# A change to a kernel

A Trainium2 kernel in Tile. Each change is traced through the code before it is run; then its result is given, and at the end why.

## The inputs

From the reference program:

~~~python
D_MODEL = 1024
BATCH = 1
SEQ = 1024
DEPTH = 1
DEC_BATCH = 1
DEC_SEQ = 1024
PAST_LEN = 128
BRANCH_W = D_MODEL // 2
N_BRANCH = 4
CONV_W = 4
NORM_EPS = 1e-6
LRU_W = BRANCH_W
LRU_BLOCKS = 4
LRU_BLOCK_W = LRU_W // LRU_BLOCKS
LRU_C = 8.0
GLA_HEADS = 4
GLA_DK = BRANCH_W // 2 // GLA_HEADS
GLA_DV = BRANCH_W // GLA_HEADS
GLA_RANK = 16
GLA_TAU = 16.0
GLA_CHUNK = 64
DN_HEADS = 4
DN_DK = BRANCH_W // DN_HEADS
DN_DV = BRANCH_W // DN_HEADS
DN_CHUNK = 64
S5_GROUP_W = 16
S5_GROUPS = BRANCH_W // S5_GROUP_W
S5_STATE = 64
IN_WIDTHS = (
    LRU_W, LRU_W,
    GLA_HEADS * GLA_DK, GLA_HEADS * GLA_DK, GLA_HEADS * GLA_DV, BRANCH_W, 2 * GLA_RANK,
    3 * BRANCH_W, BRANCH_W, 4 * DN_HEADS,
    BRANCH_W, BRANCH_W,
)
D_IN = sum(IN_WIDTHS)
kernel_name = 'hybrid_bidir_rglru_gla_gdn_s5'
_first_inputs = setup_inputs
_narrow_inputs = setup_inputs
~~~

The reference program's inputs, by name, type and shape:

~~~text
x_prompt: float32 [1, 1024, 1024]
x_sample: float32 [1, 1024, 1024]
norm_g: float32 [1, 1024]
w_in: float32 [1, 1024, 5680]
lru_conv_w: float32 [1, 4, 512]
lru_conv_b: float32 [1, 512]
lru_w_a: float32 [1, 2, 4, 128, 128]
lru_b_a: float32 [1, 2, 512]
lru_w_x: float32 [1, 2, 4, 128, 128]
lru_b_x: float32 [1, 2, 512]
lru_lambda: float32 [1, 2, 512]
gla_w_up: float32 [1, 2, 16, 256]
gla_b_up: float32 [1, 2, 256]
gla_norm_g: float32 [1, 128]
dn_conv_w: float32 [1, 4, 1536]
dn_a_log: float32 [1, 2, 4]
dn_dt_bias: float32 [1, 2, 4]
dn_norm_g: float32 [1, 128]
s5_lambda_re: float32 [1, 2, 32, 64]
s5_lambda_im: float32 [1, 2, 32, 64]
s5_log_dt: float32 [1, 2, 32]
s5_b_re: float32 [1, 2, 32, 64, 16]
s5_b_im: float32 [1, 2, 32, 64, 16]
s5_c_re: float32 [1, 2, 32, 16, 64]
s5_c_im: float32 [1, 2, 32, 16, 64]
s5_d: float32 [1, 512]
s5_w_glu: float32 [1, 512, 512]
s5_b_glu: float32 [1, 512]
w_branch: float32 [1, 4, 512, 1024]
w_merge_gate: float32 [1, 4, 1024, 1024]
b_merge_gate: float32 [1, 4, 1024]
w_out: float32 [1, 1024, 1024]
final_norm_g: float32 [1024]
~~~

## The kernel

This version passes the check below. Parts that the changes do not touch are left out, as marked.

~~~python
from contextlib import ExitStack
import concourse.bass as bass
import concourse.tile as tile
from concourse import mybir
from concourse._compat import with_exitstack
F32 = mybir.dt.float32
F32R = mybir.dt.float32r
I32 = mybir.dt.int32
AF = mybir.ActivationFunctionType
ALU = mybir.AluOpType
AX = mybir.AxisListType
PSUM = bass.MemoryType.PSUM
DRAM = bass.MemoryType.DRAM
D = 1024
T = 1024
W = 512
NT = T // 128
EPS = 1e-6
BIG = 1e30
LRU_X, LRU_G = 0, 512
GLA_Q, GLA_K, GLA_V, GLA_G, GLA_LR = 1024, 1280, 1536, 2048, 2560
DN_QKV, DN_G, DN_BA = 2592, 4128, 4640
S5_U, S5_G = 4656, 5168
# ... lines 24 to 29 stand in the diff
    def pool(name, bufs=1, space=None, stack=ctx, side=None):
        kw = {} if space is None else {"space": space}
        if side:
# ... lines 33 to 46 stand in the diff
                    self.at = (line[0], i)
# ... lines 48 to 55 stand in the diff
    ps = {}
    def banks(stack, **nb):
        ps["pool"] = pool(nm("psp"), 1, PSUM, stack)
        ps["nb"] = nb
    def bank(tag):
        return ps["pool"].tile([128, 512], F32, tag=tag, bufs=ps["nb"][tag], name=nm(tag))
    def weave(*gens):
        live = [[(x[2:] or (0.0,))[0], (1.0 - (x[2:] or (0.0,))[0]) / x[0], x[1]] for x in gens]
# ... lines 64 to 72 stand in the diff
                          reason="program order")
    def mm(*a, **kw):
        PE.matmul(*a, **kw)
    def transpose(*a):
        PE.transpose(*a)
    def act(out, in_, func, **kw):
        return S.activation(out=out, in_=in_, func=func, **kw)
    def tt(eng, out, a, b, op):
        eng.tensor_tensor(out, a, b, op)
    def ts(eng, out, a, s1, s2, o1, o2=None):
        if o2 is None:
            eng.tensor_scalar(out, a, s1, None, o1)
        else:
            eng.tensor_scalar(out, a, s1, s2, o1, o2)
    def stt(out, a, s, b, o1, o2):
        V.scalar_tensor_tensor(out, a, s, b, o1, o2)
# ... lines 89 to 91 left out
    HALVES = (slice(0, 512), slice(512, 1024))
    def nm(p):
        cnt[0] += 1
        return f"{p}{cnt[0]}"
# ... lines 96 to 144 left out
        for _ in range(3):
# ... lines 146 to 151 left out
        return tc.high_priority(offset=n)
    def split_tile(pl, size, srcs, n, tag="w", rb=2, hb=2, to=None):
        raw = pl.tile([128, size], F32, tag=tag + "raw", bufs=rb, name=nm("raw"))
        if to:
            hi, lo = to
# ... lines 157 to 166 stand in the diff
        per = min(kt, size // m)
        out = []
        for q in range(0, kt, per):
            def srcs(raw, q=q):
                yield (raw[:, :per * m].rearrange("p (k c) -> p k c", k=per),
                       src[(k0 + q) * 128:(k0 + q + per) * 128, c0:c0 + m].rearrange("(k p) c -> p k c", p=128))
            hi, lo = split_tile(pl, size, srcs, per * m, "w", rb, hb)
            for k in range(per):
                out.append((hi[:, k * m:(k + 1) * m], lo[:, k * m:(k + 1) * m]))
# ... lines 176 to 185 stand in the diff
    def mm3(out, ws, xs):
        run(mm3_steps(out, ws, xs))
    def put_y(y, s, n, b):
        dma(ysp[s, n, b * 128:(b + 1) * 128], y)
    w_in = A["w_in"][0]
# ... lines 191 to 197 left out
    qkv_d = dr.tile([8, 4, 128, T], F32, name="qkv_d")
    gat_d = dr.tile([8, 128, T], F32, name="gat_d")
# ... lines 200 to 206 left out
    def make_xn(s, st, bufs=1):
        xp = pool(f"xp{s}", bufs, stack=st)
        ss = xp.tile([128, NT], F32, name=f"ss{s}")
        xn = [xnp.tile([128, 2, T], F32R, tag=f"xn{k}", name=f"xn{s}_{k}") for k in range(8)]
        def gen():
            for g in range(2):
# ... lines 213 to 219 left out
                ms = xp.tile([128, 4], F32, tag="ms", name=nm("ms"))
# ... lines 221 to 224 left out
                for k in range(8):
# ... lines 226 to 229 left out
                    act(xn[k][:, 0, c], p, AF.Copy, scale=norm_g[:, k:k + 1])
                    stt(xn[k][:, 1, c], p, norm_g[:, k:k + 1], xn[k][:, 0, c].bitcast(F32),
                        ALU.mult, ALU.subtract)
# ... lines 233 to 252 stand in the diff
                    mm(p[:, :256], a, b, start=(n == 0), stop=(n == 23))
                    n += 1
            with soon():
                evac(i, p[:, :256])
    def gate_steps(xn, wp, c0, out):
        def evac(hf, sl, p):
# ... lines 259 to 279 stand in the diff
        raw = pl_.tile([128, size], F32, tag="wraw", bufs=rb, name=nm("raw"))
        v = raw.rearrange("p (k c) -> p k c", k=8)
        for c0, n, col0 in ((0, 32, GLA_LR), (32, 16, DN_BA), (48, 16, DN_BA)):
# ... lines 283 to 291 left out
        for sl in HALVES:
            p = bank("pj")
            for k, w in enumerate(ws):
                if k:
                    mm(p[:48], w[:, 0:48], xn[k][:, 1, sl], start=False, stop=False)
                mm(p[:112], w, xn[k][:, 0, sl], start=(k == 0), stop=(k == 7))
                if k == 0:
                    mm(p[:48], w[:, 0:48], xn[k][:, 1, sl], start=False, stop=False)
# ... lines 300 to 306 stand in the diff
        pv = p[:, 0:384].rearrange("p (c x) -> p c x", c=8)
        z = pl.tile([128, 2, 2, 4, 8], F32, name=f"z{s}")
# ... lines 309 to 317 left out
        act(e, e, AF.Exp, scale=-1.0)
        lp = log1p_acc(pl, e, [128, 128], "z")
        lnb = pl.tile([128, 64], F32, name=f"lnb{s}")
        stt(lnb, zf[:, 0:64], 0.0, lp[:, 0:64], ALU.min, ALU.subtract)
# ... lines 322 to 327 stand in the diff
        gd = gf.rearrange("p (d x) -> p d x", d=2)
        ts(V, g[:, :, 0], gd, 196608.0, None, ALU.add)
        ts(V, g[:, :, 0], g[:, :, 0], 196608.0, None, ALU.subtract)
# ... lines 331 to 336 stand in the diff
        mm(pg[:, 64:128], t_lo, f2(g[:, 1]), start=True, stop=True)
        mm(pg[:, 128:256], ones, g.rearrange("p d x y -> p (d x y)"), start=True, stop=True)
        GG = pl.tile([128, 2, 2, 2, 32], F32, name=f"GG{s}")
        V.tensor_copy(GG.rearrange("p a d x y -> p (a d x y)"), pg[:, 0:256])
# ... lines 341 to 403 stand in the diff
            p = bank("cr")
            for c in range(4):
                transpose(p[:, c * 128:(c + 1) * 128], qs[:, g, c * 128:(c + 1) * 128], ident)
            i = act(LN[:, 0, g * 16:(g + 1) * 16].rearrange("p (r c) -> p r c", c=4),
                    p.rearrange("p (c r x) -> p r c x", c=4, x=32)[:, :, :, 0], AF.Ln, bias=eps_t)
        act(LN[:, 1], LN[:, 1], AF.Ln, bias=eps_t)
        last_ln[:] = [i]
    def dn_rows(s, pr, LN, pl):
        wt = lambda shape, tag: pl.tile(shape, F32, tag=tag, name=nm(tag))
# ... lines 413 to 450 left out
        pr.update(scl=scl, sch=sch, ex=ex)
# ... lines 452 to 455 left out
        wt = lambda shape, tag, bufs=None: pl.tile(shape, F32, tag=tag, name=nm(tag), bufs=bufs)
        slab = lambda: pl.tile([128, T], F32, tag="sl", bufs=8, name=nm("sl"))
# ... lines 458 to 519 left out
        of = lambda t_, b: t_[b * 64:b * 64 + 64, 0:256].rearrange("p (q x) -> p q x", q=4)
# ... lines 521 to 588 left out
        wt = lambda shape, tag, bufs=None: pl.tile(shape, F32, tag=tag, name=nm(tag), bufs=bufs)
        slab = lambda: pl.tile([128, T], F32, tag="sl", bufs=9, name=nm("sl"))
# ... lines 591 to 596 left out
        at, qd = [], []
# ... lines 598 to 615 left out
        for g4 in range(2):
# ... lines 617 to 625 left out
        X = []
# ... lines 627 to 684 left out
    def norm_out(pl, tag, ots, ng, sg, dst, sq, on, wait=1, wait2=0):
        wt = lambda shape, tag: pl.tile(shape, F32, tag=tag, name=nm(tag))
# ... lines 687 to 700 left out
        for g4 in range(2):
            p = bank(tag)
            for c in range(4):
                transpose(p[:, c * 128:(c + 1) * 128], on3[:, g4 * 4 + c], ident)
            sl = slice(g4 * 512, (g4 + 1) * 512)
            stt(y[:, sl], p, ng[:, 0:1], sg[:, sl], ALU.mult, ALU.mult)
# ... lines 707 to 788 stand in the diff
            for hf in range(2):
                sl = slice(hf * 512, (hf + 1) * 512)
                p = bank("gl")
# ... lines 792 to 821 left out
            for g4 in range(2):
                p = bank("gl")
                for c in range(4):
# ... lines 825 to 831 stand in the diff
                p = bank("gl")
# ... lines 833 to 841 left out
            for i in range(1, NT - 1):
                c = i if d == 0 else 7 - i
                cn = c + 1 if d == 0 else c - 1
                stt(Smd[:, cn], Smd[:, c], sm[:, 1, c:c + 1], Smd[:, cn], ALU.mult, ALU.add)
# ... lines 846 to 858 stand in the diff
            pz = [bank("gl").rearrange("p (c d n) -> p c d n", c=2, d=2) for h in range(2)]
            for j in range(2):
                cs = slice((c2 + j) * 128, (c2 + j + 1) * 128)
# ... lines 862 to 865 left out
            for h in range(2):
                sc = wt([128, 2, 128], f"sc{h}")
# ... lines 868 to 873 stand in the diff
                cs = slice(c * 128, (c + 1) * 128)
                o = slice(j * 128, (j + 1) * 128)
                use = [d for d in range(2) if (c > 0 if d == 0 else c < 7)]
                for n, d in enumerate(use):
                    for h in range(2):
                        mm(po[h][:, o], qd[d][hp[h], cs], Sm[d][hp[h], c], start=(n == 0), stop=False)
                for h in range(2):
# ... lines 881 to 887 stand in the diff
            for e in ends:
                run(e) if _ else next(e)
# ... lines 890 to 894 left out
    def cmul(ore, oim, are, aim, bre, bim, ta, tb, eng=V):
# ... lines 896 to 902 left out
    def s5_rot(rot, pl):
        for qd in range(NQ):
            gs = slice(qd * 4, qd * 4 + 4)
            E = pl.tile([128, 3, 4, 128], F32, tag="E", name=nm("E"))
            V.memset(E[:, 0, :, 0:1], 1.0)
            V.memset(E[:, 1, :, 0:1], 0.0)
            for lv in range(7):
                m = 1 << lv
                b0, b1 = bc(rot[:, 0, lv, gs], m), bc(rot[:, 1, lv, gs], m)
                e0, e1 = E[:, 0, :, 0:m], E[:, 1, :, 0:m]
                f0, f1 = E[:, 0, :, m:2 * m], E[:, 1, :, m:2 * m]
                tv = pl.tile([128, 4, 64], F32, tag="tm", name=nm("tm"))[:, :, 0:m]
                tv2 = pl.tile([128, 4, 64], F32, tag="tm2", name=nm("tm2"))[:, :, 0:m]
                if lv == 0:
                    for ri in range(2):
                        V.tensor_copy(E[:, ri, :, 1:2], rot[:, ri, 0, gs].unsqueeze(2))
                    continue
                tt(V, f0, e0, b0, ALU.mult)
                tt(V, tv, e1, b1, ALU.mult)
                tt(V, f0, f0, tv, ALU.subtract)
                tt(G, f1, e0, b1, ALU.mult)
                tt(G, tv2, e1, b0, ALU.mult)
                tt(G, f1, f1, tv2, ALU.add)
            G.tensor_copy(E[:, 2], bc(rot[:, 0, 7, gs], 128))
            G.memset(E[0:64, 2, :, 0:1], 0.0)
            G.memset(E[64:128, 2, :, 127:128], 0.0)
            yield
            dma(rot_d[qd], E)
    def s5_setup(pl, rot):
# ... lines 932 to 935 left out
        lre, lim = t32(), t32()
# ... lines 937 to 942 stand in the diff
        ldt = t32()
        for d in range(2):
            dma(ldt[d * 64:(d + 1) * 64], A["s5_log_dt"][0, d].partition_broadcast(64))
# ... lines 946 to 967 left out
        act(cs, r, AF.Sin, scale=0.5)
# ... lines 969 to 978 left out
        are, aim = pw[:, 0, 1], pw[:, 1, 1]
# ... lines 980 to 1000 left out
        for _ in range(3):
# ... lines 1002 to 1006 left out
        with ExitStack() as st:
# ... lines 1008 to 1018 left out
            cc = ep.tile([128, 2, 32, 16], F32, name="s5cc")
            for i, nme in enumerate(("s5_c_re", "s5_c_im")):
                p = bank("st")
                for b in range(4):
# ... lines 1023 to 1028 stand in the diff
            for ri in range(2):
                for t_ in range(8):
                    V.tensor_copy(pwo[0:64, 0, ri, :, t_], pw[0:64, ri, 7 - t_])
# ... lines 1032 to 1038 left out
            for qd in range(NQ):
                gs = slice(qd * 4, qd * 4 + 4)
                prod = {}
                for io, src in ((0, bb), (1, cc)):
# ... lines 1043 to 1057 left out
                    tt(eng, M[:, :, 1], M[:, :, 1], tq4, ALU.add)
                    if io == 1:
                        ts(eng, M[:, :, 1], M[:, :, 1], -1.0, None, ALU.mult)
# ... lines 1061 to 1066 stand in the diff
                    for g in range(4):
                        transpose(p[:, g * 128:(g + 1) * 128],
                                     Mi[:, g, ri].rearrange("p j t -> p (j t)"), ident)
                    S.copy(Ti[:, :, ri], p.rearrange("p (g n) -> p g n", g=4))
                dma(tin_d[qd], Ti)
                for ri in range(2):
                    V.tensor_copy(CA[0:64, ri, :, 8:15], Mo[0:64, :, ri, 0:7])
# ... lines 1074 to 1079 stand in the diff
                        mm(p[g * 32:g * 32 + 16, 0:240], bb[:, ri, qd * 4 + g],
                           CA[:, ri, g].rearrange("p l i -> p (l i)"), start=(ri == 0), stop=(ri == 1))
# ... lines 1082 to 1089 left out
    def s5_core(s, xn, wp, pl):
        wt = lambda shape, tag, bufs=None: pl.tile(shape, F32, tag=tag, name=nm(tag), bufs=bufs)
        def u_block(b):
# ... lines 1093 to 1109 stand in the diff
                for g in range(4):
                    mm(p[:, g * 128:(g + 1) * 128], tin[:, g, ri], uT[:, g], start=True, stop=True)
                pz.append(p.rearrange("p (g n) -> p g n", g=4))
            return uT, E, pz
        def scan(qd, uT, E, pz):
# ... lines 1115 to 1144 left out
        def tail(qd, uT, tk, tout, s0, s1):
# ... lines 1146 to 1153 left out
            act(zt[0][:, qd % 2 * 4:qd % 2 * 4 + 4], p.rearrange("p (g c) -> p g c", g=4), AF.Gelu_apprx_tanh)
            if qd % 2 == 1:
# ... lines 1156 to 1173 stand in the diff
                sg = fp.tile([128, 512], F32, tag=tag, bufs=2, name=nm("fg"))
                act(sg, p, AF.Sigmoid, bias=bmg[:, n, m:m + 1])
                dma(gs_d[s, n, m, :, sl], sg)
            yield from proj_steps(xn, wp, A["w_merge_gate"][0, n], m * 128, 128, ev)
            done.add((s, n, m))
# ... lines 1179 to 1205 left out
    def beside(gen, n, other):
        for i, _ in enumerate(gen):
            if i % n == n - 1:
                next(other, None)
            yield
        run(other)
# ... lines 1212 to 1215 left out
                sg = yp.tile([128, 512], F32, tag="sg", bufs=2, name=nm("sg"))
# ... lines 1217 to 1238 left out
                sg = yp.tile([128, 512], F32, tag="sg", bufs=2, name=nm("sg"))
# ... lines 1240 to 1243 left out
                    sg = yp.tile([128, 512], F32, tag="sg", bufs=2, name=nm("sg"))
# ... lines 1245 to 1266 left out
        for hf, sl in enumerate(HALVES):
# ... lines 1268 to 1318 left out
                        def srcs(raw, k=k, cs=cs):
                            yield raw, A["w_out"][0, k * 128:(k + 1) * 128, cs]
# ... lines 1321 to 1327 left out
                finish(0, 4)
# ... lines 1329 to 1342 stand in the diff
    wp = (pool("wp"), 512, 2, 4)
    ident = cp.tile([128, 128], F32, name="ident")
    G.memset(ident, 0.0)
    G.affine_select(out=ident, in_=ident, pattern=[[-1, 128]], compare_op=ALU.not_equal,
                    fill=1.0, base=0, channel_multiplier=1)
    norm_g = col(A["norm_g"][0], 8, "norm_g")
    with ExitStack() as st:
        banks(st, cr=8)
        xn, g = make_xn(0, st, 2)
        weave((2, g))
    def last_part(s, mg, me):
        xn = None
# ... lines 1355 to 1362 left out
    for s in range(nseq):
        if s:
            xn = last_part(s - 1, mg, me)
        with ExitStack() as br:
            fp = pool(f"fg{s}", 1, stack=br)
            bp = pool(f"bp{s}", 1, stack=br)
            with ExitStack() as st:
# ... lines 1370 to 1372 left out
                if s == 0:
                    with ExitStack() as st2:
                        sp = pool("small", 1, stack=st2)
                        ones = cp.tile([128, 128], F32, name="ones")
# ... lines 1377 to 1399 left out
                        dn_cw = cp.tile([128, 12, 4], F32, name="dn_cw")
# ... lines 1401 to 1406 left out
                        lru_cw = cp.tile([128, 4, 4], F32, name="lru_cw")
# ... lines 1408 to 1423 left out
                        sp8 = cp.tile([128, 8], F32, name="sp8")
# ... lines 1425 to 1433 left out
                        sp8n = cp.tile([128, 8], F32, name="sp8n")
                        ts(V, sp8n, sp8, -1.0, None, ALU.mult)
                        gla_bn = cp.tile([128, 2, 2], F32, name="gla_bn")
                        ts(V, gla_bn, gla_bu, -1.0, None, ALU.mult)
# ... lines 1438 to 1471 stand in the diff
        with ExitStack() as st:
            banks(st, pj=3, cr=1, r0=1, r1=1, ot=2)
            yp = pool(f"my{s}", 1, stack=st)
            with ExitStack() as s2:
                cpl = pool(f"dr{s}", 1, stack=s2)
                cor = chain(*(dn_core2(s, h, xn, pr, cpl) for h in range(4)))
                later = [(2, m) for m in range(7, 0, -1)]
# ... lines 1479 to 1487 left out
                steps = 96 + 96 + 3 * 64 + 16 * sum((s, n, m) not in done for n in (0, 1, 3) for m in range(8))
                each = 110
# ... lines 1490 to 1496 stand in the diff
        'lru_w_x', 'lru_b_x', 'lru_lambda', 'gla_w_up', 'gla_b_up', 'gla_norm_g', 'dn_conv_w',
# ... lines 1498 to 1519 left out
~~~

## The check

Each version is built for the chip and then run in the instruction-level simulator with its race detector on. The run must end, and the outputs must be finite and agree with the reference within bounds. A version can fail by a data race, a semaphore race, a deadlock, NaN or inf, wrong values, a read of memory that it has not written, or a refusal by the build. The simulator fills memory that was never written with NaN and refuses most reads of bytes that still belong to an earlier tile. Tile gives a tile its slot at its first write; tiles of one tag take their slots in the order in which the code first writes them, while other ready work may be reordered; a deadlock over slots is found when the kernel is built.

## Change 1, to the kernel above

~~~diff
--- before.py
+++ after.py
@@ -24,6 +24,96 @@
 G5 = 32
 TC = 8
 NQ = 8
+class Clock:
+    NEUTRAL = ("Copy", "Square", "Abs", "Relu", "Identity")
+    def __init__(self):
+        self.t = dict.fromkeys("PVSGD", 0.0)
+        self.ready, self.used, self.birth, self.slots, self.stored = {}, {}, {}, {}, {}
+        self.acc, self.behind, self.func = 0.0, 0, None
+    def new(self, key, bufs, name):
+        q = self.slots.setdefault(key, [])
+        if len(q) >= bufs:
+            self.birth[name] = self.used.get(q[-bufs], 0.0)
+        q.append(name)
+    @staticmethod
+    def free(ap):
+        n = 1
+        for _, k in ap.ap[1:]:
+            n *= k
+        return n
+    @staticmethod
+    def region(ap):
+        lo = hi = ap.offset
+        for st, k in ap.ap:
+            lo, hi = lo + min(0, st * (k - 1)), hi + max(0, st * (k - 1))
+        return lo, hi
+    def cost(self, eng, what, out, ins, kw):
+        n = max([self.free(x) for x in ins] + [self.free(out)])
+        if eng == "P":
+            n = self.free(ins[-1])
+            if what == "transpose":
+                return 109.0
+            if ins[0].dtype == F32R:
+                return n / 2.4 + 13.6
+            return 2 * max(n / 1.2 + 4, self.free(ins[0]) / 1.2 + 4)
+        if eng == "V":
+            if "scan" in what:
+                return 300 + 2.25 * n
+            return 90 + 1.15 * n
+        if eng == "G":
+            return 320 + 2.1 * n if what == "tensor_tensor" else 150 + n
+        f = kw.get("func")
+        f = getattr(f, "name", str(f)) if f is not None else "Copy"
+        table = 0.0
+        if f not in self.NEUTRAL and f != self.func:
+            self.func, table = f, 1280.0
+        return 200 + 0.84 * n + table
+    def op(self, eng, what, a, kw):
+        aps = [x for x in a if hasattr(x, "tensor")] + [x for k, x in kw.items() if k != "out" and hasattr(x, "tensor")]
+        out = kw["out"] if "out" in kw else aps.pop(0)
+        now, name = self.t["P"], out.tensor.name
+        r = max(self.birth.get(name, 0.0), self.ready.get(name, 0.0))
+        for x in aps:
+            r = max(r, self.ready.get(x.tensor.name, 0.0))
+        dur = self.cost(eng, what, out, aps, kw)
+        if eng == "P":
+            start = max(now, r)
+            self.t["P"] = start + dur
+            done = start + dur + 230
+        else:
+            done = max(r, self.t[eng], now) + dur + 130
+            self.t[eng] = max(self.t[eng], now) + dur
+        self.note(name, aps, done)
+    def note(self, name, aps, done):
+        if self.behind:
+            done = self.t["P"]
+        self.ready[name] = max(self.ready.get(name, 0.0), done)
+        for x in (name, *(x.tensor.name for x in aps)):
+            self.used[x] = max(self.used.get(x, 0.0), done)
+        if not self.behind:
+            self.acc = max(self.acc, done)
+    def move(self, out, src):
+        now = self.t["P"]
+        r = max(now, self.birth.get(out.tensor.name, 0.0))
+        if src.space == DRAM:
+            lo, hi = self.region(src)
+            for l2, h2, t in self.stored.get(src.tensor.name, ()):
+                if l2 <= hi and lo <= h2:
+                    r = max(r, t)
+        else:
+            r = max(r, self.ready.get(src.tensor.name, 0.0))
+        n = 4.0
+        for _, k in out.ap:
+            n *= k
+        done = max(r, self.t["D"]) + 2300 + n / 180
+        self.t["D"] = max(self.t["D"], now) + n / 180
+        if out.space == DRAM:
+            self.stored.setdefault(out.tensor.name, []).append((*self.region(out), done))
+            self.used[src.tensor.name] = max(self.used.get(src.tensor.name, 0.0), done)
+        else:
+            self.note(out.tensor.name, (), done)
+class At(float):
+    pass
 @with_exitstack
 def tile_hybrid_trunk(ctx: ExitStack, tc: tile.TileContext, A):
     nc = tc.nc
@@ -33,14 +123,23 @@
             kw["side"] = side
         if space is not DRAM:
             kw["reuse_waits"] = "tile"
-        return stack.enter_context(tc.tile_pool(name=name, bufs=bufs, **kw))
+        return Pool(stack.enter_context(tc.tile_pool(name=name, bufs=bufs, **kw)), bufs)
+    clk = Clock()
+    class Pool:
+        def __init__(self, p, bufs):
+            self.p, self.bufs = p, bufs
+        def tile(self, *a, **kw):
+            t = self.p.tile(*a, **kw)
+            clk.new((id(self), kw.get("tag") or kw.get("name")), kw.get("bufs") or self.bufs, t.tensor.name)
+            return t
     class Line:
-        def __init__(self, eng, on=True):
-            self.eng, self.on, self.at = eng, on, None
+        def __init__(self, eng, key, on=True):
+            self.eng, self.key, self.on, self.at = eng, key, on, None
         def __getattr__(self, name):
             f = getattr(self.eng, name)
             def call(*a, **kw):
                 i = f(*a, **kw)
+                clk.op(self.key, name, a, kw)
                 if line[0] and self.on:
                     if self.at and self.at[0] == line[0]:
                         after(i, self.at[1])
@@ -48,8 +147,10 @@
                 return i
             return call
     line = [0]
-    V, S, G, PE = Line(nc.vector, False), Line(nc.scalar, False), Line(nc.gpsimd, False), Line(nc.tensor)
-    dma = nc.sync.dma_start
+    V, S, G, PE = Line(nc.vector, "V", False), Line(nc.scalar, "S", False), Line(nc.gpsimd, "G", False), Line(nc.tensor, "P")
+    def dma(out, src):
+        clk.move(out, src)
+        return nc.sync.dma_start(out, src)
     cp = pool("const")
     dr = pool("dram", space=DRAM)
     xnp = pool("xnp")
@@ -64,9 +165,46 @@
         while live:
             e = min(live, key=lambda x: x[0])
             try:
-                e[0] += e[1] * (next(e[2]) or 1.0)
+                x = next(e[2])
+                e[0] += e[1] * (x if isinstance(x, (int, float)) and x and not isinstance(x, At) else 1.0)
             except StopIteration:
                 live.remove(e)
+    class Chain:
+        def __init__(self, gen):
+            self.gen, self.at, self.acc, self.dense, self.live = gen, 0.0, 0.0, False, True
+        def when(self):
+            return self.at() if callable(self.at) else self.at
+        def step(self):
+            clk.acc = 0.0
+            try:
+                x = next(self.gen)
+            except StopIteration:
+                self.live, x = False, "E"
+            self.acc = max(self.acc, clk.acc)
+            self.dense = x == "D"
+            if not self.dense:
+                self.at = x if isinstance(x, At) or callable(x) else self.acc
+                self.acc = 0.0
+    def mesh(chains, fill=None):
+        line[0] = nm("l")
+        chains, fill, holder = [Chain(g) for g in chains], fill and Chain(fill), None
+        while live := [x for x in chains if x.live]:
+            now = clk.t["P"]
+            small = [x for x in live if not x.dense and (w := x.when()) is not None and w <= now]
+            x = small[0] if small else holder
+            if x is None:
+                dense = [x for x in live if x.dense] or ([fill] if fill and fill.live else [])
+                if dense:
+                    x = holder = dense[0]
+                else:
+                    x = min((x for x in live if x.when() is not None), key=lambda x: x.when())
+            x.step()
+            if holder is x and not x.dense:
+                holder = None
+        while fill and holder is fill:
+            fill.step()
+            holder = fill if fill.dense else None
+        line[0] = 0
     def after(i, j):
         tc.add_manual_dep(i.ins, j.ins.name,
                           mybir.DependencyInfo(mybir.DependencyClass.NoSync, mybir.DependencyReason.DATA),
@@ -157,10 +295,12 @@
         else:
             hi = pl.tile([128, size], F32R, tag=tag + "hi", bufs=hb, name=nm("hi"))
             lo = pl.tile([128, size], F32R, tag=tag + "lo", bufs=hb, name=nm("lo"))
+        clk.behind += 1
         for view, src in srcs(raw):
             dma(view, src)
         S.copy(hi[:, :n], raw[:, :n])
         tt(G, lo[:, :n], raw[:, :n], hi[:, :n].bitcast(F32), ALU.subtract)
+        clk.behind -= 1
         return hi, lo
     def wcols(wp, src, k0, kt, c0, m):
         pl, size, rb, hb = wp
@@ -176,10 +316,10 @@
         return out
     def mm3_steps(out, ws, xs):
         for k, (wh, wl) in enumerate(ws):
+            yield "D"
             xh, xl = xs(k)
             for n, (a, b) in enumerate(((wh, xh), (wh, xl), (wl, xh))):
                 mm(out, a, b, start=(k == 0 and n == 0), stop=(k == len(ws) - 1 and n == 2))
-            yield
     def run(gen):
         for _ in gen:
             pass
@@ -233,20 +373,22 @@
                 yield
         return xn, gen()
     def proj_steps(xn, wp, src, c0, m, evac, tag="pj"):
+        yield "D"
         ws = wcols(wp, src, 0, 8, c0, m)
         for hf, sl in enumerate(HALVES):
             p = bank(tag)
             yield from mm3_steps(p[:m], ws, lambda k: (xn[k][:, 0, sl], xn[k][:, 1, sl]))
             with soon():
                 evac(hf, sl, p[:m])
-    def proj_cm(*a):
-        run(proj_steps(*a))
     def proj_tok(xn, wp, src, c0, toks, evac):
+        yield "D"
         ws = wcols(wp, src, 0, 8, c0, 256)
         for i, tsl in enumerate(toks):
             p = bank("pj")
             n = 0
             for k in range(8):
+                if k % 2 == 0:
+                    yield "D"
                 wh, wl = ws[k]
                 xh, xl = xn[k][:, 0, tsl], xn[k][:, 1, tsl]
                 for a, b in ((xh, wh), (xh, wl), (xl, wh)):
@@ -259,21 +401,20 @@
             act(out[:, sl], p, AF.Sigmoid)
             tt(V, out[:, sl], out[:, sl], p, ALU.mult)
         yield from proj_steps(xn, wp, w_in, c0, 128, evac)
-    def gate_block(*a):
-        run(gate_steps(*a))
     def conv_in(xn, wp, up, c0):
         V.memset(up[:, 0:2], 0.0)
         V.memset(up[:, T + 2:T + 3], 0.0)
         def evac(hf, sl, p):
             S.copy(up[:, 2 + hf * 512:2 + (hf + 1) * 512], p)
-        proj_cm(xn, wp, w_in, c0, 128, evac)
+        yield from proj_steps(xn, wp, w_in, c0, 128, evac)
     def conv(out, up, cw, bias=None):
+        n = out.shape[1]
         if bias is None:
-            ts(V, out, up[:, 0:T], cw[:, 0:1], None, ALU.mult)
+            ts(V, out, up[:, 0:n], cw[:, 0:1], None, ALU.mult)
         else:
-            ts(V, out, up[:, 0:T], cw[:, 0:1], bias, ALU.mult, ALU.add)
+            ts(V, out, up[:, 0:n], cw[:, 0:1], bias, ALU.mult, ALU.add)
         for j in range(1, 4):
-            stt(out, up[:, j:j + T], cw[:, j:j + 1], out, ALU.mult, ALU.add)
+            stt(out, up[:, j:j + n], cw[:, j:j + 1], out, ALU.mult, ALU.add)
     def misc(s, xn, wp, pl):
         t = pl.tile([48, T], F32, name=f"misc{s}")
         pl_, size, rb, hb = wp
@@ -300,7 +441,7 @@
             S.copy(t[:, sl], p[64:112])
             tt(V, t[:, sl], t[:, sl], p[:48], ALU.add)
         return t
-    def dn_prep(s, ms, pl):
+    def dn_prep(s, ms, pr, pl):
         p = bank("cr")
         for c in range(NT):
             transpose(p[:, c * 48:(c + 1) * 48], ms[:, c * 128:(c + 1) * 128], ident[0:48, 0:48])
@@ -322,6 +463,7 @@
         g = pl.tile([128, 2, 2, 32], F32, name=f"g{s}")
         gf = pl.tile([128, 64], F32, name=f"gf{s}")
         stt(gf, zf[:, 64:128], 0.0, lp[:, 64:128], ALU.max, ALU.add)
+        yield
         gv = gf.rearrange("p (x c) -> p x c", c=8)
         tt(V, gv, gv, bc(dn_ea, 8), ALU.mult)
         ts(V, gf, gf, -1.0, -256.0, ALU.mult, ALU.max)
@@ -331,6 +473,7 @@
         tt(V, g[:, :, 1], gd, g[:, :, 0], ALU.subtract)
         beta = cp.tile([128, 64], F32, tag="beta", name=f"beta{s}")
         act(beta, lnb, AF.Exp)
+        yield
         pg = bank("cr")
         f2 = lambda a: a.rearrange("p x y -> p (x y)")
         mm(pg[:, 0:64], t_up, f2(g[:, 0]), start=True, stop=True)
@@ -341,63 +484,66 @@
         dec = cp.tile([128, 2, 32], F32, tag="dec", name=f"dec{s}")
         tt(V, dec, GG[:, 1, :, 0], GG[:, 1, :, 1], ALU.add)
         act(dec, dec, AF.Exp)
-        return dict(G=GG, lnb=lnb.rearrange("p (d x) -> p d x", d=2), beta=beta, dec=dec.rearrange("p d x -> p (d x)"))
-    def dn_proj(s, xn, wp, pl, LN, rows, pr, ms, tp):
+        pr.update(G=GG, lnb=lnb.rearrange("p (d x) -> p d x", d=2), beta=beta, dec=dec.rearrange("p d x -> p (d x)"))
+    def dn_proj(s, xn, wp, pl, LN, pr, tp):
         wt = lambda shape, tag, bufs=2: pl.tile(shape, F32, tag=tag, name=nm(tag), bufs=bufs)
-        def first(h, i):
-            up = wt([128, T + 4], "dup")
-            conv_in(xn, wp, up, DN_QKV + i * 512 + h * 128)
-            cv = wt([128, T], "dcv")
-            conv(cv, up, dn_cw[:, i * 4 + h])
-            sg = wt([128, T], "dsg")
-            act(sg, cv, AF.Sigmoid)
-            tt(G, cv, cv, sg, ALU.mult)
-            return cv, sg
-        def second(h, i, cv, sg):
-            u = s * 4 + h
-            if i < 2:
-                dma(qkv_d[u, i], cv)
-            if i == 0:
-                act(sg, cv, AF.Square)
-                p = bank("sm")
-                rows = [slice(32 * (h % 2 * 2 + hf), 32 * (h % 2 * 2 + hf) + 1) for hf in range(2)]
-                for r, sl in zip(rows, HALVES):
-                    mm(p[r], ones[:, 0:1], sg[:, sl], start=True, stop=True)
-                for r in rows:
-                    S.copy(qs[r, h // 2], p[r])
-            if i >= 1:
-                dst = wt([128, 8, 128], "dtk")
-                for g4 in range(2):
-                    p = bank("cr")
-                    for c in range(4):
-                        cc = g4 * 4 + c
-                        transpose(p[:, c * 128:(c + 1) * 128], cv[:, cc * 128:(cc + 1) * 128], ident)
-                    S.copy(dst[:, g4 * 4:g4 * 4 + 4], p.rearrange("p (c n) -> p c n", c=4))
-                dma(qkv_d[u, 1 + i].rearrange("p (c n) -> p c n", c=8), dst)
-                if i == 1:
-                    act(sg, dst.rearrange("p c n -> p (c n)"), AF.Square)
-                    V.tensor_reduce(LN[:, 1, h * 8:h * 8 + 8], sg.rearrange("p (c n) -> p c n", c=8), AX.X, ALU.add)
+        made = []
+        def first():
+            for h in range(4):
+                for i in range(3):
+                    if len(made) > 1:
+                        yield lambda: 0.0 if len(made) < 2 else None
+                    up = wt([128, T + 4], "dup")
+                    yield from conv_in(xn, wp, up, DN_QKV + i * 512 + h * 128)
+                    cv = wt([128, T], "dcv")
+                    conv(cv, up, dn_cw[:, i * 4 + h])
+                    sg = wt([128, T], "dsg")
+                    act(sg, cv, AF.Sigmoid)
+                    clk.acc = 0.0
+                    tt(G, cv, cv, sg, ALU.mult)
+                    made.append((h, i, cv, sg, clk.acc))
+                gt = wt([128, T], "dgt", 1)
+                yield from gate_steps(xn, wp, DN_G + h * 128, gt)
+                dma(gat_d[s * 4 + h], gt)
+        def second():
+            for _ in range(12):
+                yield lambda: made[0][4] if made else None
+                h, i, cv, sg, _ = made[0]
+                u = s * 4 + h
+                if i < 2:
+                    dma(qkv_d[u, i], cv)
+                if i == 0:
+                    act(sg, cv, AF.Square)
+                    yield
+                    p = bank("sm")
+                    rows = [slice(32 * (h % 2 * 2 + hf), 32 * (h % 2 * 2 + hf) + 1) for hf in range(2)]
+                    for r, sl in zip(rows, HALVES):
+                        mm(p[r], ones[:, 0:1], sg[:, sl], start=True, stop=True)
+                    for r in rows:
+                        S.copy(qs[r, h // 2], p[r])
+                if i >= 1:
+                    dst = wt([128, 8, 128], "dtk")
+                    for g4 in range(2):
+                        p = bank("cr")
+                        for c in range(4):
+                            cc = g4 * 4 + c
+                            transpose(p[:, c * 128:(c + 1) * 128], cv[:, cc * 128:(cc + 1) * 128], ident)
+                        S.copy(dst[:, g4 * 4:g4 * 4 + 4], p.rearrange("p (c n) -> p c n", c=4))
+                    dma(qkv_d[u, 1 + i].rearrange("p (c n) -> p c n", c=8), dst)
+                    if i == 1:
+                        act(sg, dst.rearrange("p c n -> p (c n)"), AF.Square)
+                        V.tensor_reduce(LN[:, 1, h * 8:h * 8 + 8], sg.rearrange("p (c n) -> p c n", c=8), AX.X, ALU.add)
+                made.pop(0)
+                if (h, i) == (3, 1):
+                    yield
+                    dn_norms(qs, LN)
+                    rows_ = dn_rows(s, pr, LN, tp)
+                    next(rows_)
+                    yield
+                    run(rows_)
         qs = pl.tile([128, 2, 512], F32, name=nm("qs"))
         G.memset(qs, 0.0)
-        pend = None
-        for h in range(4):
-            for i in range(4):
-                if (h, i) == (0, 1):
-                    pr.update(dn_prep(s, ms, tp))
-                if i < 3:
-                    new = (h, i) + first(h, i)
-                else:
-                    new = None
-                    if h == 3:
-                        dn_norms(qs, LN)
-                        next(rows)
-                    gt = wt([128, T], "dtk")
-                    gate_block(xn, wp, DN_G + h * 128, gt)
-                    dma(gat_d[s * 4 + h], gt)
-                if pend:
-                    second(*pend)
-                pend = new
-                yield
+        return second(), first()
     last_ln = []
     def dn_norms(qs, LN):
         for g in range(2):
@@ -707,82 +853,79 @@
             if wait2 and g4 == 0:
                 yield wait2
         put_y(y, *dst)
-    def lru_block(s, b, xn, wp, pl):
-        two = ("r", "i", "sg")
+    def lru_all(s, xn, wp, pl):
+        two = ("r", "i")
         wt = lambda shape, tag, dt=F32: pl.tile(shape, dt, tag=tag, name=nm(tag), bufs=2 if tag in two else 1)
-        up = wt([128, T + 4], "up")
-        conv_in(xn, wp, up, LRU_X + b * 128)
-        yield
-        xc = wt([128, T], "xc")
-        conv(xc, up, lru_cw[:, b], lru_cb[:, b:b + 1])
-        xh, xl = wt([128, T], "xh", F32R), wt([128, T], "xl", F32R)
-        S.copy(xh, xc)
-        tt(G, xl, xc, xh.bitcast(F32), ALU.subtract)
-        def srcs(raw):
-            v = raw[:, :512].rearrange("p (a d c) -> p a d c", a=2, d=2)
-            yield v[:, 0], A["lru_w_a"][0, :, b].rearrange("d i j -> i d j")
-            yield v[:, 1], A["lru_w_x"][0, :, b].rearrange("d i j -> i d j")
-        hi, lo = split_tile(pl, 512, srcs, 512, "lw", 1, 1)
-        sg = wt([128, T], "sg")
-        gate = gate_steps(xn, wp, LRU_G + b * 128, sg)
-        def half():
-            for _ in range(8):
-                next(gate, None)
-        half()
-        yield 0.4
-        hv = []
-        for d in range(2):
-            gts = []
-            for gi, bias in ((0, lru_ba), (1, lru_bx)):
-                r = wt([128, T], ("r", "i")[gi])
-                mi = slice((gi * 2 + d) * 128, (gi * 2 + d + 1) * 128)
-                for hf in range(2):
-                    sl = slice(hf * 512, (hf + 1) * 512)
-                    p = bank("lr")
-                    for n, (a, x) in enumerate(((hi, xh), (hi, xl), (lo, xh))):
-                        mm(p, a[:, mi], x[:, sl], start=(n == 0), stop=(n == 2))
-                    act(r[:, sl], p, AF.Sigmoid, bias=bias[:, d, b:b + 1])
-                gts.append(r)
-                if gi == 0:
-                    if d == 0:
-                        half()
-                        run(gate)
-                    yield 0.4
-            r, ig = gts
-            j = d * 4 + b
-            tt(G, ig, ig, xc, ALU.mult)
-            a = wt([128, T], "a")
-            act(a, r, AF.Exp, scale=sp8n[:, j:j + 1])
-            act(r, r, AF.Tanh, scale=sp8[:, j:j + 1])
-            a2 = wt([128, T + 4], "up")[:, 0:T]
-            act(a2, a, AF.Square)
-            stt(r, a2, 1.0, r, ALU.add, ALU.mult)
-            act(r, r, AF.Sqrt)
-            tt(V, ig, ig, r, ALU.mult)
-            if d == 0:
-                V.tensor_tensor_scan(ig, a, ig, 0.0, ALU.mult, ALU.add)
-            else:
-                V.tensor_tensor_scan(ig[:, ::-1], a[:, ::-1], ig[:, ::-1], 0.0, ALU.mult, ALU.add)
-            hv.append(ig)
+        def front(b):
+            up = wt([128, T + 4], "up")
+            yield from conv_in(xn, wp, up, LRU_X + b * 128)
+            xc = wt([128, T], "xc")
+            xh, xl = wt([128, T], "xh", F32R), wt([128, T], "xl", F32R)
+            cb = lru_cb[:, b:b + 1]
+            for sl in HALVES:
+                conv(xc[:, sl], up[:, sl.start:sl.stop + 3], lru_cw[:, b], cb)
+                S.copy(xh[:, sl], xc[:, sl])
+                tt(G, xl[:, sl], xc[:, sl], xh[:, sl].bitcast(F32), ALU.subtract)
+            def srcs(raw):
+                v = raw[:, :512].rearrange("p (a d c) -> p a d c", a=2, d=2)
+                yield v[:, 0], A["lru_w_a"][0, :, b].rearrange("d i j -> i d j")
+                yield v[:, 1], A["lru_w_x"][0, :, b].rearrange("d i j -> i d j")
+            hi, lo = split_tile(pl, 512, srcs, 512, "lw", 1, 1)
+            return xc, xh, xl, hi, lo
+        def products(b, xc, xh, xl, hi, lo):
+            r, ig = ([wt([128, T], t_) for _ in range(2)] for t_ in two)
+            for d in range(2):
+                for gi, (dst, bias) in enumerate(((r[d], lru_ba), (ig[d], lru_bx))):
+                    mi = slice((gi * 2 + d) * 128, (gi * 2 + d + 1) * 128)
+                    for sl in HALVES:
+                        p = bank("lr")
+                        for n, (a, x) in enumerate(((hi, xh), (hi, xl), (lo, xh))):
+                            mm(p, a[:, mi], x[:, sl], start=(n == 0), stop=(n == 2))
+                        act(dst[:, sl], p, AF.Sigmoid, bias=bias[:, d, b:b + 1])
+                    yield At(0.0)
+                tt(G, ig[d], ig[d], xc, ALU.mult)
+            return r, ig
+        def scans(b, r, ig):
+            sg = wt([128, T], "sg")
+            gate = gate_steps(xn, wp, LRU_G + b * 128, sg)
+            for d in range(2):
+                j = d * 4 + b
+                a = wt([128, T], "a")
+                act(a, r[d], AF.Exp, scale=sp8n[:, j:j + 1])
+                act(r[d], r[d], AF.Tanh, scale=sp8[:, j:j + 1])
+                a2 = wt([128, T], "a2")
+                act(a2, a, AF.Square)
+                stt(r[d], a2, 1.0, r[d], ALU.add, ALU.mult)
+                act(r[d], r[d], AF.Sqrt)
+                tt(V, ig[d], ig[d], r[d], ALU.mult)
+                h = ig[d]
+                if d == 0:
+                    V.tensor_tensor_scan(h, a, h, 0.0, ALU.mult, ALU.add)
+                else:
+                    V.tensor_tensor_scan(h[:, ::-1], a[:, ::-1], h[:, ::-1], 0.0, ALU.mult, ALU.add)
+            yield from gate
+            tt(G, ig[0], ig[0], ig[1], ALU.add)
+            tt(V, sg, ig[0], sg, ALU.mult)
+            put_y(sg, s, 0, b)
+        new = yield from front(0)
+        for b in range(4):
             yield
-        tt(G, hv[0], hv[0], hv[1], ALU.add)
-        tt(V, sg, hv[0], sg, ALU.mult)
-        put_y(sg, s, 0, b)
-        yield 0.01
+            got = yield from products(b, *new)
+            if b < 3:
+                new = yield from front(b + 1)
+            yield from scans(b, *got)
     def gla_pair(s, pr, xn, ms, wp, pl):
         wt = lambda shape, tag, dt=F32: pl.tile(shape, dt, tag=tag, name=nm(tag))
         q, k = wt([128, T], "q"), wt([128, T], "k")
         for t_, c0 in ((q, GLA_Q), (k, GLA_K)):
             def ev(hf, sl, p, t_=t_):
                 S.copy(t_[:, sl], p)
-            proj_cm(xn, wp, w_in, c0 + pr * 128, 128, ev)
-            yield
+            yield from proj_steps(xn, wp, w_in, c0 + pr * 128, 128, ev)
         vt = wt([128, 8, 256], "vt")
         def evv(i, p):
             V.tensor_copy(vt[:, i], p)
-        proj_tok(xn, wp, w_in, GLA_V + pr * 256,
-                 [slice(c * 128, (c + 1) * 128) for c in range(NT)], evv)
-        yield
+        yield from proj_tok(xn, wp, w_in, GLA_V + pr * 256,
+                            [slice(c * 128, (c + 1) * 128) for c in range(NT)], evv)
         qd, ki, Sm = [], [], []
         for d in range(2):
             Ab, Rl = wt([128, T], "Ab"), wt([128, T], "Rl")
@@ -825,7 +968,7 @@
                     cc = g4 * 4 + c
                     transpose(p[:, c * 128:(c + 1) * 128], k_[:, cc * 128:(cc + 1) * 128], ident)
                 S.copy(kT[:, g4 * 4:g4 * 4 + 4], p.rearrange("p (c n) -> p c n", c=4))
-            yield 0.3
+            yield
             Smd = wt([128, 8, 128], f"Sm{d}")
             own = (slice(0, 4), slice(4, 7)) if d == 0 else (slice(4, 8), slice(1, 4))
             for cg in own:
@@ -846,13 +989,14 @@
             use_c = slice(1, 8) if d == 0 else slice(0, 7)
             tt(V, Smd[:, use_c], Smd[:, use_c], bc(sm[:, 0, use_c], 128), ALU.mult)
             Sm.append(Smd)
-            yield
+            if d == 0:
+                yield At(0.0)
         sgs = []
         for h in range(2):
             sg = wt([128, T], "qk"[h])
-            gate_block(xn, wp, GLA_G + (pr * 2 + h) * 128, sg)
+            yield from gate_steps(xn, wp, GLA_G + (pr * 2 + h) * 128, sg)
             sgs.append(sg)
-            yield
+        yield
         ot = [wt([128, 8, 128], "kT"), wt([128, 8, 128], "Rl")]
         hp = [slice(0, 64), slice(64, 128)]
         for c2 in range(0, NT, 2):
@@ -868,6 +1012,7 @@
                 tt(V, sc, pz[h][:, :, 1], dmul.unsqueeze(1).to_broadcast([128, 2, 128]), ALU.mult)
                 V.copy_predicated(sc, m_su.unsqueeze(1).to_broadcast([128, 2, 128]), pz[h][:, :, 0])
                 scs.append(sc)
+            yield
             po = [bank("gl") for h in range(2)]
             for j in range(2):
                 c = c2 + j
@@ -881,7 +1026,8 @@
                     mm(po[h][:, o], scs[h][:, j], vt[:, c, h * 128:(h + 1) * 128], start=False, stop=True)
             for h in range(2):
                 S.copy(ot[h][:, c2:c2 + 2], po[h][:, 0:256].rearrange("p (c n) -> p c n", c=2))
-            yield
+            yield At(0.0)
+        yield
         ends = [norm_out(pl, "gl", [ot[h]], gla_ng, sgs[h], (s, 1, pr * 2 + h), wt([128, T], ("Ab", "qd0")[h]),
                          ot[h].rearrange("p c n -> p (c n)")) for h in range(2)]
         for _ in range(2):
@@ -937,6 +1083,7 @@
         for src, dst in ((A["s5_lambda_re"], lre), (A["s5_lambda_im"], lim)):
             ld = pl.tile([32, 2, 64], F32, tag="lld", name=nm("lld"))
             dma(ld, src[0].rearrange("d g p -> g d p"))
+            yield
             p = bank("st")
             transpose(p[:, 0:32], ld.rearrange("g d p -> g (d p)"), ident[0:32, 0:32])
             V.tensor_copy(dst, p[:, 0:32])
@@ -1023,6 +1170,7 @@
                     ld = ep.tile([128, 2, 64], F32, tag="cld", name=nm("cld"))
                     for d in range(2):
                         dma(ld[:, d], A[nme][0, d, b * 8:(b + 1) * 8].rearrange("g i p -> (g i) p"))
+                    yield
                     transpose(p[:, b * 128:(b + 1) * 128], ld.rearrange("x d p -> x (d p)"), ident)
                 V.tensor_copy(cc[:, i].rearrange("p g i -> p (g i)"), p)
             pwo = ep.tile([128, 2, 2, 32, 8], F32, name="s5pwo")
@@ -1061,6 +1209,7 @@
                     prod[io] = M
                 Mi, Mo = prod[0], prod[1]
                 dma(tout_d[qd], Mo.rearrange("p g r t i -> p g r (t i)"))
+                yield
                 Ti = ep.tile([128, 4, 2, 128], F32, tag="Ti", name=nm("Ti"))
                 for ri in range(2):
                     p = bank("st")
@@ -1074,6 +1223,7 @@
                     V.tensor_copy(CA[64:128, ri, :, 0:7], Mo[64:128, :, ri, 1:8])
                     ts(V, CA[:, ri, :, 7], cc[:, ri, gs], 1.0 if ri == 0 else -1.0, None, ALU.mult)
                 Kt = ep.tile([16, 4, 240], F32, tag="Kt", name=nm("Kt"))
+                yield
                 p = bank("st")
                 for ri in range(2):
                     for g in range(4):
@@ -1093,17 +1243,18 @@
             ub = wt([128, 8, 128], "ub")
             def ev(hf, sl, p):
                 S.copy(ub[:, :, hf * 64:(hf + 1) * 64], p.rearrange("p (c t) -> p t c", t=8))
-            for i, _ in enumerate(proj_steps(xn, wp, w_in, S5_U + b * 128, 128, ev)):
-                if i % 4 == 3:
-                    yield 0.2
+            yield from proj_steps(xn, wp, w_in, S5_U + b * 128, 128, ev)
             dma(u_d[s, b].rearrange("g (j t) c -> (g j) t c", t=8), ub)
-        def head(qd):
+        def load(qd):
             tin = wt([128, 4, 2, 128], "tin")
             uT = wt([128, 4, 128], "uT", 2)
             E = wt([128, 3, 4, 128], "E", 2)
+            clk.acc = 0.0
             dma(uT, u_d[s, qd // 2, qd % 2 * 4:qd % 2 * 4 + 4].rearrange("g x c -> x g c"))
             dma(tin, tin_d[qd])
             dma(E, rot_d[qd])
+            return At(clk.acc), tin, uT, E
+        def head(tin, uT, E):
             pz = []
             for ri in range(2):
                 p = bank("s5")
@@ -1156,18 +1307,21 @@
                 for t_ in range(8):
                     dma(z_d[s, qd // 2].rearrange("(g i) t c -> t i g c", g=8)[t_], zt[0][t_ * 16:(t_ + 1) * 16])
         yield from u_block(0)
-        pend = None
+        pend, t = None, 0.0
         for qd in range(NQ):
+            at, *got = load(qd)
             if qd % 2 == 0 and qd < NQ - 2:
                 yield from u_block(qd // 2 + 1)
-            new = head(qd)
-            yield 0.1
+            yield at
+            new = head(*got)
             if pend:
+                yield At(t)
                 tail(*pend)
+            clk.acc = 0.0
             pend = (qd, *scan(qd, *new))
-            yield 0.9
+            t = clk.acc
+        yield At(t)
         tail(*pend)
-        yield 0.1
     def pre_gates(s, blocks, xn, wp, fp, tag="fg"):
         for n, m in blocks:
             def ev(hf, sl, p):
@@ -1329,14 +1483,10 @@
     nseq = 2
     done = set()
     pre = [[(n, m) for m in (1, 5, 3, 7, 2, 6, 4) for n in (0, 1, 3)] + [(0, 0)] for _ in range(2)]
-    def blocks(gen, n):
-        for i, _ in enumerate(gen):
-            if i % n == n - 1:
-                yield
-    def early(s, n, start, xn, wp, fp):
-        r, pre[s] = pre[s][:n], pre[s][n:]
-        return [(n, blocks(pre_gates(s, r, xn, wp, fp), 16), start)] if n else []
-    NP = ((2, 0, 11, 4, 2, 3, 3), (0, 0, 10, 4, 2, 4, 2))
+    def gates(s, xn, wp, fp):
+        while pre[s]:
+            yield from pre_gates(s, [pre[s].pop(0)], xn, wp, fp)
+            yield "E"
     def chain(*gens):
         for g in gens:
             yield from g
@@ -1438,34 +1588,26 @@
                 pr = {}
                 LN = tp.tile([128, 2, 32], F32, name=nm("LN"))
                 dp = pool(f"dp{s}", 1, stack=st)
-                rows = dn_rows(s, pr, LN, tp)
-                todo = [(16, dn_proj(s, xn, wp, dp, LN, rows, pr, ms, tp))]
-                todo += early(s, NP[s][0], 0.2, xn, wp, fp)
+                todo = [dn_prep(s, ms, pr, tp), *dn_proj(s, xn, wp, dp, LN, pr, tp)]
                 if s == 0:
                     rot = bp.tile([128, 2, 8, 32], F32, name="rot")
-                    todo.append((8, s5_setup(pool("s5s", 1, stack=st), rot)))
-                weave(*todo)
-                weave(*early(s, NP[s][1], 0, xn, wp, fp))
-                run(rows)
+                    todo.append(s5_setup(pool("s5s", 1, stack=st), rot))
+                mesh(todo, gates(s, xn, wp, fp))
             with ExitStack() as st:
                 banks(st, pj=3, lr=2, dn=3)
                 pl = pool(f"lru{s}", 1, stack=st)
                 cpl = pool(f"dc{s}", 1, stack=st)
-                lru = chain(*(lru_block(s, b, xn, wp, pl) for b in range(4)))
                 cor = chain(*(dn_core1(s, p, pr, cpl) for p in range(2)))
-                todo = [(30, cor), (16, lru), *early(s, NP[s][2], 0.15, xn, wp, fp)]
+                todo = [cor, lru_all(s, xn, wp, pl)]
                 if s == 0:
-                    todo.append((8, s5_rot(rot, pool("s5e", 1, stack=st)), 0.1))
-                weave(*todo)
-                weave(*early(s, NP[s][3], 0, xn, wp, fp))
+                    todo.append(s5_rot(rot, pool("s5e", 1, stack=st)))
+                mesh(todo, gates(s, xn, wp, fp))
             with ExitStack() as st:
                 banks(st, pj=3, gl=3, s5=2)
                 spl = pool(f"s5p{s}", 1, stack=st)
                 pl = pool(f"gla{s}", 1, stack=st)
                 gla = chain(*(gla_pair(s, p, xn, ms, wp, pl) for p in range(2)))
-                weave((54, gla), (12, s5_core(s, xn, wp, spl)),
-                      *early(s, NP[s][4], 0.3, xn, wp, fp),
-                      *early(s, NP[s][5], 0.85, xn, wp, fp))
+                mesh([s5_core(s, xn, wp, spl), gla], gates(s, xn, wp, fp))
         me = ExitStack()
         mp = pool(f"mg{s}", 1, stack=me, side="right")
         mg = [mp.tile([128, T], F32, name=f"mg{s}_{m}") for m in range(8)]
@@ -1490,7 +1632,7 @@
                 weave((4 * each, cor), (steps, mer))
                 line[0] = 0
             ys, ld = branch(2)
-            run(beside(pre_gates(s, later[:NP[s][6]], xn, wp, yp, "sg"), 2, ld))
+            run(beside(pre_gates(s, later[:3 - s], xn, wp, yp, "sg"), 2, ld))
             run(merge(s, 2, xn, mg, wp, yp, ys))
     last_part(nseq - 1, mg, me)
 _INS = ['x_prompt', 'x_sample', 'norm_g', 'w_in', 'lru_conv_w', 'lru_conv_b', 'lru_w_a', 'lru_b_a',
~~~

### Trace

1. Hunks in order.
- `Clock` and `At`: host-side arithmetic only, no instruction.
- `pool` returns a `Pool` wrapper; `Line` and `dma` report to the clock.
- `weave` accepts strings; `Chain` and `mesh` are new and turn on `line[0]`, which chains PE instructions with NoSync edges.
- `split_tile` gets a `behind` counter.
- `mm3_steps`, `proj_steps`, `proj_tok` yield "D" before work; `proj_cm` and `gate_block` go; `conv_in` becomes a generator; `conv` takes its width from `out`.
- `dn_prep` becomes a generator filling `pr`; `dn_proj` splits into `first` and `second`; new tag `dgt`.
- `lru_block` becomes `lru_all`; new tag `a2`, `sg` goes from two slots to one.
- `gla_pair`, `s5_setup`, `s5_core` get other yields; `s5_core` gets `load`.
- `early` and `NP` go; `gates` is the filler for three `mesh` calls.

2. Does the clock break on any operand? `op` takes positional operands with `tensor`, pops the first as output, or takes `kw["out"]`. `act` passes `out=`; `mm(p, a, b)` leaves ins = [a, b]; `V.memset(up[:, 0:2], 0.0)` leaves ins empty, and `max([] + [self.free(out)])` still has one entry. `tensor_scalar` with `None` and floats drops those by `hasattr`. `ap.ap` as [step, count] and `offset` fit the access pattern type. Whether a whole tile carries `tensor`, `ap` and `space` is not decided by printed lines; whole tiles already go straight into engine calls and take `rearrange`, which suits an access-pattern-like object.

3. Does `mesh` keep weight and `pj` slots to one user at a time? A dense chain becomes `holder` and stays so until a step ends non-dense. Another chain that reaches "D" stops before `wcols`, because `proj_steps` opens with `yield "D"`. So while chain X is between two k steps, only non-dense steps slip in. `proj_steps` at m=128, size 512 uses two split tiles against four `hi` slots; `proj_tok` at 256 uses four, exactly `hb=4`. Their next owner starts after all matmuls of the first were emitted. The exclusivity closes on `if holder is x and not x.dense: holder = None`.

4. Can `mesh` stop with nobody selectable? The last branch takes `min` over chains with `when()` not None. `first` returns None only with two entries in `made`; then `second` gives `made[0][4]`, or a number if it is in mid-item. `second` returns None only with `made` empty; then `first` has not started, is at its own wait, which then gives 0.0, or is running its projection or its gate. Twelve entries are appended and twelve are taken. After (3,2), `first` ends with the gate and `second` drains. No empty `min`.

5. Slots in `dn_proj`. Trip 0: cv0, sg0; trip 1: cv1, sg1; `made` has two. Trip 2 stops at `if len(made) > 1`. `second` on (0,0) writes the Square into sg0, yields, multiplies from sg0, copies rows, then `made.pop(0)`. Only then does `first` resume and write cv2 in slot 0. All readers of cv0 and sg0 are emitted earlier. A middle trip, (1,0) after (0,2), has the gate of head 0 between; `dgt` has one slot, written by the gate and read by the DMA to `gat_d` before the next head's first write. Last trip (3,2): the same rule. No first write precedes the last read of its slot's prior tile.

6. Are `qs`, `LN` and `pr` complete when `dn_rows` runs? It is called after (3,1). By then `qs` has rows for heads 0 to 3 at i=0, and `LN[:, 1, h*8:h*8+8]` has h=0..3, since (3,1) reduces before the pop. `dn_norms` then writes `LN[:, 0]`. `pr` is filled by `dn_prep`, first in `todo`, with start 0.0; it has only two yields in printed lines and, as `small[0]`, runs whenever its time passed. Eleven projections come before (3,1), so it has finished. `qs` is assigned before either generator body runs. `dn_rows` finishes inside `second`, before `dn_core1`.

7. PSUM tags in that stage. `dn_prep` reads `p` into `z`, and takes `pg` after a later yield; its readers in printed lines follow in the same step. `second` takes `cr` and `sm` and copies out with no yield between. `s5_setup` holds one `st` bank across its new yields in the `cld` loop, but only its own chain uses `st`, and `ld` of trip b is transposed before the DMA of trip b+1. In `dn_rows` the banks are left out; between its two parts only one yield lies, and a smaller set of `cr` users than earlier.

8. `lru_all`. Order: front(0), products(0), front(1), scans(0), products(1). Front(1) writes `xc`, `xh`, `xl`, `lwhi`, `lwlo`, one slot each; products(0) emitted its last reads, `tt(G, ig[d], ig[d], xc, ...)` included. `r` and `i` have two slots; products(1) refills them after scans(0) used both directions and `put_y` was issued. `a` and `a2` at d=1 follow the d=0 scan and `stt`. Is `a2` extra space? It adds 4096 bytes; `sg` loses 4096; no growth.

9. The split convolution. Half 0 reads `up[:, 0:515]`, half 1 `up[:, 512:1027]`. With n=512 and j=3 the last column is 1026 = T+2, which `V.memset(up[:, T + 2:T + 3], 0.0)` wrote; columns 0, 1 are zeroed and 2..1025 come from the two evacuations. Column 1027 is never read. Results equal the full-width form.

10. Recurrence arithmetic: per direction Exp, Tanh, Square, (a²+1)·tanh, Sqrt, times i·x, forward or reversed scan; `j = d * 4 + b` as before. The sum and gate follow `yield from gate`. Values agree.

11. `s5_core`. `load(2)` reads `u_d[s, 1]`: u_block(1) was emitted at qd=0. `load(6)` reads block 3, emitted at qd=4. `tin`, one slot: load(1) follows head(0). `uT`, two slots: load(2) takes slot 0, whose last reader tail(0) was emitted at qd=1. `E`(2) likewise follows scan(0). The order head, tail, scan holds the two `s5` banks as before; the bank tag of `tail` is left out, but that order is unchanged and the count is still 2.

12. `gla_pair`: the new yield after `scs` comes after both `pz` banks were read by `copy_predicated`; `po` is taken later and copied before `yield At(0.0)`. A tail cutting in therefore finds no `gl` bank held. The `q`, `k` retagging as gates comes after both d trips.

13. Does the forced PE order cause a cycle? Edges go from each PE instruction to the one emitted before it. Apart from the `s5` banks, which `head` holds over `tail` until the VectorE reads in `scan` (VectorE is not chained, and those reads do not need `tail`), every data and slot dependence found in steps 3 to 12 points backward in emission, so these close no cycle. NoSync adds no semaphore, and PE runs its matmuls in program order.

14. Filler. `gates` pops one block, and "E" comes after `done.add`. At the end of a mesh a half-done block is completed by `while fill and holder is fill`, before `pj` closes. Leftover blocks in `pre[s]` stay outside `done`; `steps` counts such blocks, so merging knows of absent ones, though its body is left out.

15. Space: `dgt` adds 4 KiB per partition in the first stage; the total cannot be formed from printed lines.

16. Weighing. No certain fault found. The riskiest new access is the reuse of `dcv`/`dsg` across two chains, closed by `if len(made) > 1` with the pop after the last use. What remains is the 4 KiB of `dgt`, a slot cycle in omitted code, and attributes of tiles. The forecast is a pass.

Verdict before the run: it passes the check (chance of passing: 73 in 100).

### Result

The version passed the check.

## Why change 1 passed

A near version deadlocked:

~~~text
DeadlockException: Deadlock detected!
Tile tin1006_6353 (needed by I-6357, InstDMACopy from kernel.py::153) is waiting for a slot of tag 'tin' of pool 's5p0' (bufs=1); all of that tag's slots are held by tin969_6165.
Tile tout1034_6468 (needed by I-6470, InstDMACopy from kernel.py::153) is waiting for a slot of tag 'tout' of pool 's5p0' (bufs=1); all of that tag's slots are held by tout996_6319.
Tile tk1035_6469 (needed by I-6471, InstDMACopy from kernel.py::153) is waiting for a slot of tag 'tk' of pool 's5p0' (bufs=1); all of that tag's slots are held by tk997_6320.
[cut]
~~~

From that version to this one:

~~~diff
--- before.py
+++ after.py
@@ -196,11 +196,9 @@
                 dense = [x for x in live if x.dense] or ([fill] if fill and fill.live else [])
                 if dense:
-                    x = dense[0]
+                    x = holder = dense[0]
                 else:
                     x = min((x for x in live if x.when() is not None), key=lambda x: x.when())
             x.step()
-            if x.dense:
-                holder = x
-            elif holder is x:
+            if holder is x and not x.dense:
                 holder = None
         while fill and holder is fill:
@@ -376,4 +374,5 @@
         return xn, gen()
     def proj_steps(xn, wp, src, c0, m, evac, tag="pj"):
+        yield "D"
         ws = wcols(wp, src, 0, 8, c0, m)
         for hf, sl in enumerate(HALVES):
@@ -383,4 +382,5 @@
                 evac(hf, sl, p[:m])
     def proj_tok(xn, wp, src, c0, toks, evac):
+        yield "D"
         ws = wcols(wp, src, 0, 8, c0, 256)
         for i, tsl in enumerate(toks):
~~~

The riskiest place is the shared weight pool, `wp = (pool("wp"), 512, 2, 4)`. `proj_steps` at m=128 takes two `hi`/`lo` pairs of the four slots and `proj_tok` takes all four, so under the forced PE order a second projection must not begin its `wcols` while one is open if the two together need more than four pairs.

The opening `yield "D"` keeps that right. A chain woken as `small` stops before `wcols`, `not x.dense` keeps it out, and only `x = holder = dense[0]` admits it once no holder is left.

In the near version `wcols` ran inside the waking step, and `if x.dense: holder = x` let that step take the holder from an unfinished projection. For example, `s5_core` can go from `scan` through `load` into `u_block` while `gla_pair` is inside `proj_tok`: 4 + 2 = 6 pairs for four slots. The new weights then wait for matmuls emitted later, which `line` chains on PE behind the matmuls needing those weights.

The printed part of the message names only `tin`, `tout` and `tk` of pool `s5p0`, the pool of `s5_core`. These are likely followers of the stalled PE order; the weight pair is not among them. The deciding rule comes from the code: slot counts plus the PE chain.

On a chip. No chip run of this version is shown, and a pass in the simulator leaves that open.

The trace in hindsight. The forecast was right, and step 3 decided it: it named the opening `yield "D"`, the holder, and four pairs against `hb=4`. The near version differs in just those lines.

Step 6 is false in "Eleven projections come before (3,1)". Three heads give three convolution inputs and one gate each, twelve, and (3,0) makes thirteen; `dn_prep` still finishes first.

Step 7 on `dn_rows` rested on left-out lines, as did part of step 13 and the tail's bank in step 11. Step 2 left the attributes of whole tiles open. The pass settles these for this build, together with the space doubt of step 15.

To carry over. When generators that share a weight pool are interleaved under a forced PE order, check that each one yields before its first slot-taking write and that no waking step can displace an unfinished holder. Count the slots of two open projections against `bufs`.
